# A change to a kernel

A Trainium2 kernel in Tile. Each change is traced through the code before it is run; then its result is given, and at the end why.

## The inputs

From the reference program:

~~~python
D_MODEL = 2048
BATCH = 1
SEQ = 512
DEPTH = 1
CHUNK = 64
N_META = 16
SSM_WIDTH = D_MODEL // 2
SSM_GROUP = 16
SSM_GROUPS = SSM_WIDTH // SSM_GROUP
SSM_STATE = 64
SB_WIDTH = D_MODEL // 2
SB_HEADS = 8
SB_HEAD_DIM = SB_WIDTH // SB_HEADS
Q_BLOCK = 128
IN_WIDTH = 2 * SSM_WIDTH + 4 * SB_WIDTH
DEEPNORM_ALPHA = (2.0 * DEPTH) ** 0.25
DEEPNORM_BETA = (8.0 * DEPTH) ** -0.25
LN_EPS = 1e-5
DT_MIN = 1e-3
DT_MAX = 1e-1
kernel_name = "hybrid_s5_stickbreaking_gated_deepnorm"
~~~

The reference program's inputs, by name, type and shape:

~~~text
x: float32 [1, 512, 2048]
meta_tokens: float32 [16, 2048]
w_in: float32 [1, 2048, 6144]
ssm_lambda_re: float32 [1, 64, 64]
ssm_lambda_im: float32 [1, 64, 64]
ssm_log_dt: float32 [1, 64]
ssm_b_re: float32 [1, 64, 64, 16]
ssm_b_im: float32 [1, 64, 64, 16]
ssm_c_re: float32 [1, 64, 16, 64]
ssm_c_im: float32 [1, 64, 16, 64]
ssm_d: float32 [1, 64, 16]
w_glu: float32 [1, 1024, 2048]
b_glu: float32 [1, 2048]
w_branch_ssm: float32 [1, 1024, 2048]
w_branch_sb: float32 [1, 1024, 2048]
w_gate: float32 [1, 2048, 4096]
b_gate: float32 [1, 4096]
w_out: float32 [1, 2048, 2048]
ln_gain: float32 [1, 2048]
ln_bias: float32 [1, 2048]
~~~

## The kernel

This version passes the check below. Parts that the changes do not touch are left out, as marked.

~~~python
from contextlib import ExitStack
import concourse.bass as bass
import concourse.tile as tile
from concourse import mybir
from concourse._compat import with_exitstack
F32 = mybir.dt.float32
F32R = mybir.dt.float32r
BF16 = mybir.dt.bfloat16
I32 = mybir.dt.int32
ACTF = mybir.ActivationFunctionType
ALU = mybir.AluOpType
PSUM = bass.MemoryType.PSUM
DRAM = bass.MemoryType.DRAM
P = 128
D = 2048
KT = D // P
T = 8
NK = 66
MK = 2
L = T * NK
S = 512
SK = S // T
NM = T * MK
HALF = ((0, 272), (272, L))
LP = 576
NT = 8
NG = 8
HOLD = 7
ALPHA = 2.0 ** 0.25
EPS = 1e-5
RMAGIC = 12582912.0
PIO2 = (1.5703125, 0.000483512878417968750, 3.13855707645416259766e-07, 6.0771005065061922e-11)
@with_exitstack
def kernel_body(
    ctx: ExitStack,
    tc: tile.TileContext,
    xT: bass.AP,
    xr: bass.AP,
    wst: bass.AP,
    lam: bass.AP,
    ldt: bass.AP,
    brep: bass.AP,
# ... lines 43 to 52 left out
):
    nc = tc.nc
    V, A, PE, SP, G = nc.vector, nc.scalar, nc.tensor, nc.sync, nc.gpsimd
    def pool(name, bufs=1, space=None, side=None):
        kw = dict(name=name, bufs=bufs)
        if space is not None:
            kw["space"] = space
        else:
            kw["reuse_waits"] = "tile"
            if side is not None:
                kw["side"] = side
        st = ExitStack()
        p = st.enter_context(tc.tile_pool(**kw))
        return p, st
    dram = ctx.enter_context(tc.tile_pool(name="dram", bufs=1, space=DRAM))
    acc_p = ctx.enter_context(tc.tile_pool(name="acc", bufs=4, space=PSUM))
    aux_p = ctx.enter_context(tc.tile_pool(name="aux", bufs=2, space=PSUM))
    aux2_p = ctx.enter_context(tc.tile_pool(name="aux2", bufs=1, space=PSUM))
    const = ctx.enter_context(tc.tile_pool(name="const", bufs=1))
    top = ctx.enter_context(tc.tile_pool(name="top", bufs=1, side="right"))
    top.tile([P, 24], F32, name="toppad")
    raw_p = ctx.enter_context(tc.tile_pool(name="raw", bufs=3))
    hi_p = ctx.enter_context(tc.tile_pool(name="hi", bufs=3))
    lo_p = ctx.enter_context(tc.tile_pool(name="lo", bufs=3))
    NCH = wst.shape[0]
    use, at_, br_ = list(range(96)), 112, []
    for kind, _ in MIX_ORDER:
        n_ = 4 if kind == "g" else 2
        (use if kind == "g" else br_).extend(range(at_, at_ + n_))
        at_ += n_
    use += list(range(96, 112)) + br_ + list(range(at_, NCH))
    def tt(out, a, b, op, eng=V):
        eng.tensor_tensor(out, a, b, op)
    def split_lo(lo, src, hi):
        tt(lo, src, hi.bitcast(F32), ALU.subtract)
    def aux(two=False):
        if two:
            return aux2_p.tile([P, 1024], F32, name="aux2")
        return aux_p.tile([P, 512], F32, name="aux")
# ... lines 92 to 94 left out
    held = {}
    def load_upto(c):
        while issued[0] <= min(c, NCH - 1):
            t = raw_p.tile([P, 1024], F32, tag="raw", name="raw")
            SP.dma_start(out=t, in_=wst[use[issued[0]]])
            raws[issued[0]] = t
            issued[0] += 1
    def prep_upto(c):
        while prepped[0] <= min(c, NCH - 1):
            i = prepped[0]
            t = raws.pop(i)
            hp, lp = held.get(i, (hi_p, lo_p))
            h = hp.tile([P, 1024], F32R, tag="hi", name="whi")
            lo = lp.tile([P, 1024], F32R, tag="lo", name="wlo")
            A.copy(h, t)
            split_lo(lo, t, h)
            his[i], los[i] = h, lo
            prepped[0] += 1
    def mm3(o, ah, al, bh, bl, start, stop):
        PE.matmul(o, ah, bh, start=start, stop=False)
        PE.matmul(o, ah, bl, start=False, stop=False)
        PE.matmul(o, al, bh, start=False, stop=stop)
    jk = lambda ap, n: ap.rearrange("p (j k) -> p j k", k=n)
    nat = lambda ap: ap.rearrange("p (k j) -> p j k", j=T)
    ud = [dram.tile([P, L], F32, name=f"ud{i}") for i in range(NT)]
    zd = [dram.tile([P, S], F32, name=f"zd{i}") for i in range(NT)]
    gd = [dram.tile([P, S], F32, name=f"gd{i}") for i in range(NT)]
    od = [dram.tile([P, S], F32, name=f"od{i}") for i in range(NT)]
    gtd = [dram.tile([P, S], F32, name=f"gtd{i}") for i in range(2 * KT)]
    sd = [dram.tile([16, NG * 240], F32, name=f"sd{i}") for i in range(NT)]
    pvd = [dram.tile([T, 64, 64], F32, name=f"pvd{r}") for r in range(2)]
# ... lines 126 to 129 left out
    def run_fillers():
        while fillers and fillers[0][0] <= piece[0]:
            fillers.pop(0)[1]()
    def schedule(items):
        fillers.extend((piece[0] + p_, f) for p_, f in items)
        fillers.sort(key=lambda t: t[0])
    def slot(pieces, finish=None, chunks=1, ahead=2):
        c = ctr[0]
        prep_upto(c + chunks - 1 + ahead)
        while pend:
            pend.pop(0)()
        h = [his.pop(c + x) for x in range(chunks)]
        lo = [los.pop(c + x) for x in range(chunks)]
        if chunks == 1:
            h, lo = h[0], lo[0]
        for k, f in enumerate(pieces):
            if k == 5 and ahead:
                load_upto(c + chunks - 1 + ahead + 3)
            run_fillers()
            f(h, lo)
            piece[0] += 1
        ctr[0] += chunks
        if finish is not None:
            pend.append(finish)
    with tc.manual_schedule():
        xp, x_st = pool("x", side="left")
        xp.tile([P, 48], F32, name="xpad")
        Xh = xp.tile([P, KT, LP], F32R, name="Xh")
        Xl = xp.tile([P, KT, LP], F32R, name="Xl")
        cp, c_st = pool("ssmc", side="right")
        ma, ma_st = pool("mainA", side="right")
        tp, t_st = pool("tmp", side="right")
        lr = tp.tile([P, P], F32, name="lr")
        li = tp.tile([P, P], F32, name="li")
        dt = tp.tile([P, P], F32, name="dt")
        xts = {}
        def load_x(c, n):
            xt = tp.tile([P, 2, L], F32, tag="xt", bufs=4, name="xt")
            SP.dma_start(out=xt[:, 0:n, :], in_=xT[:, c:c + n, :])
            xts[c] = xt[:, 0:n, :], n
            for e in range(1, n):
                xts[c + e] = xt[:, e:e + 1, :], 0
        def split_x(c):
            x, n = xts[c]
            r = x[:, 0, :].rearrange("p (j k) -> p j k", k=NK)[:, :, MK:NK]
            h, lo = jk(Xh[:, c, NM:L], SK), jk(Xl[:, c, NM:L], SK)
            A.copy(h, r)
            if n:
                m = x.rearrange("p c (j k) -> p c j k", k=NK)[:, :, :, 0:MK]
                mh_, ml_ = (t[:, c:c + n, 0:NM].rearrange("p c (j k) -> p c j k", k=MK) for t in (Xh, Xl))
                A.copy(mh_, m)
            split_lo(lo, r, h)
            if n:
                split_lo(ml_, m, mh_)
        held[3] = (tp, tp)
        first, last_ = slice(0, 256), slice(256, 1024)
        def load_part(c, cs_):
            if c not in raws:
                raws[c] = raw_p.tile([P, 1024], F32, tag="raw", name="raw")
            SP.dma_start(out=raws[c][:, cs_], in_=wst[c][:, cs_])
        def prep_part(c, cs_):
            if c not in his:
                his[c] = hi_p.tile([P, 1024], F32R, tag="hi", name="whi")
                los[c] = lo_p.tile([P, 1024], F32R, tag="lo", name="wlo")
            A.copy(his[c][:, cs_], raws[c][:, cs_])
            split_lo(los[c][:, cs_], raws[c][:, cs_], his[c][:, cs_])
        load_x(0, 1)
        load_part(0, first)
# ... lines 198 to 202 left out
        load_x(4, 2)
        for t_, src in ((dt, ldt), (lr, lam[0]), (li, lam[1])):
            SP.dma_start(out=t_, in_=src)
        load_x(6, 2)
# ... lines 207 to 213 left out
        ident = const.tile([P, P], F32, name="ident")
        sgn2 = const.tile([P, 2], F32, name="sgn2")
        sgn, nsgn = sgn2[:, 0:1], sgn2[:, 1:2]
        bg = const.tile([P, 16], F32, name="bg")
        bga = const.tile([P, 32], F32, name="bga")
        masku = const.tile([P, P], F32, name="masku")
        maskl = const.tile([P, P], F32, name="maskl")
        def load_const():
            SP.dma_start(out=ident, in_=cid)
            SP.dma_start(out=sgn2, in_=csgn)
            SP.dma_start(out=bg, in_=bglu)
            SP.dma_start(out=bga, in_=bgate)
            SP.dma_start(out=masku, in_=cmask)
        one = const.tile([P, 1], F32, name="one")
        G.memset(one, 1.0)
        nt_ = [0]
        def tmp(e, tag="g"):
            nt_[0] += 1
            return tp.tile([P, P], F32, tag="ds" + tag, bufs=11 if tag == "v" else 6, name=f"ds{nt_[0]}")
        def ts(o, a, s1, s2, op0, op1, e=V):
            e.tensor_scalar(o, a, s1, s2, op0, op1)
        def stt(o, a, s, b, op0, op1, e=V):
            if e is V:
                e.scalar_tensor_tensor(o, a, s, b, op0, op1)
            else:
                t = tp.tile([P, P], F32, tag="sttg", bufs=2, name="sttg")
                e.tensor_single_scalar(t, a, s, op0)
                tt(o, t, b, op1, e)
        def vexp(o, x0, e, tag):
            x = tmp(e, tag)
            ts(x, x0, -200.0, 100.0, ALU.max, ALU.min, e)
            yield
            n = tmp(e, tag)
            ts(n, x, 1.4426950408889634, RMAGIC, ALU.mult, ALU.add, e)
            yield
            ts(n, n, -RMAGIC, 0.0, ALU.add, ALU.add, e)
            yield
            r = tmp(e, tag)
            stt(r, n, -0.693359375, x, ALU.mult, ALU.add, e)
            yield
            stt(r, n, 2.12194440e-4, r, ALU.mult, ALU.add, e)
            yield
            q = tmp(e, tag)
            ts(q, r, 1.0 / 5040, 0.0, ALU.mult, ALU.add, e)
            yield
            for k, c in enumerate((1.0 / 720, 1.0 / 120, 1.0 / 24, 1.0 / 6, 0.5, 1.0)):
                stt(q, q, c, r, ALU.add, ALU.mult, e)
                yield
            n1 = tmp(e, tag)
            ts(n1, n, -126.0, 127.0, ALU.max, ALU.min, e)
            yield
            n2 = tmp(e, tag)
            tt(n2, n, n1, ALU.subtract, e)
            yield
            ts(n2, n2, -126.0, 127.0, ALU.max, ALU.min, e)
            yield
            s1 = tp.tile([P, P], I32, tag="ib", bufs=4, name="s1")
            ts(s1, n1, 127.0, 8388608.0, ALU.add, ALU.mult, e)
            yield
            s2 = tp.tile([P, P], I32, tag="ib", bufs=4, name="s2")
            ts(s2, n2, 127.0, 8388608.0, ALU.add, ALU.mult, e)
            yield
            stt(q, q, 1.0, s1.bitcast(F32), ALU.add, ALU.mult, e)
            yield
            tt(o, q, s2.bitcast(F32), ALU.mult, e)
            yield
        def vsincos(so, co, th, e, tag):
            n = tmp(e, tag)
            ts(n, th, 0.6366197723675814, RMAGIC, ALU.mult, ALU.add, e)
            yield
            ts(n, n, -RMAGIC, 0.0, ALU.add, ALU.add, e)
# ... lines 285 to 307 left out
            c = tmp(e, tag)
            ts(c, z, 2.443315711809948e-5, -1.388731625493765e-3, ALU.mult, ALU.add, e)
            yield
            tt(s, s, z, ALU.mult, e)
# ... lines 312 to 321 left out
            yield
            ts(c, c, 1.0, 0.0, ALU.add, ALU.add, e)
            yield
            m = tmp(e, tag)
            ts(m, n, 0.25, RMAGIC, ALU.mult, ALU.add, e)
            yield
            ts(m, m, -RMAGIC, 0.0, ALU.add, ALU.add, e)
            yield
            stt(m, m, -4.0, n, ALU.mult, ALU.add, e)
# ... lines 331 to 337 left out
            al = tmp(e, tag)
            ts(al, m2, 4.0, 0.0, ALU.is_equal, ALU.add, e)
            yield
            stt(al, m2, 0.0, al, ALU.is_equal, ALU.subtract, e)
# ... lines 342 to 357 left out
        def cmul(orr, oi, ar, ai, br, bi, shape, e):
# ... lines 359 to 363 left out
            if e not in cmt:
                if e is G:
                    cmt[e] = [hs[:, 256 * (k % 2):256 * (k % 2 + 1)] for k in range(4)]
                else:
                    t = [tp.tile([P, 2, L], F32, tag="xt", bufs=4, name=f"cmv{k}") for k in range(2)]
# ... lines 369 to 379 left out
        def power_table(tr, ti, n, w, e):
            m = 1
            while m < n:
                c = min(m, n - m)
                yield from cmul(
                    tr[:, m + 1:m + 1 + c, :], ti[:, m + 1:m + 1 + c, :],
                    tr[:, 1:1 + c, :], ti[:, 1:1 + c, :],
                    tr[:, m:m + 1, :].to_broadcast([P, c, w]),
                    ti[:, m:m + 1, :].to_broadcast([P, c, w]),
                    [P, c, w], e,
                )
                m += c
        mag = tp.tile([P, P], F32, name="mag")
        sn = tp.tile([P, P], F32, name="sn")
        cs = tp.tile([P, P], F32, name="cs")
        th = tp.tile([P, P], F32, name="th")
        be1 = cp.tile([P, T, 64], F32, name="be1")
        be2 = cp.tile([P, T, 64], F32, name="be2")
        frc = cp.tile([P, 64, 2], F32, name="frc")
        fic = cp.tile([P, 64, 2], F32, name="fic")
        mg8 = cp.tile([P, 64], F32, name="mg8")
        ebr = cp.tile([P, T, 64], F32, name="ebr")
        ebi = cp.tile([P, T, 64], F32, name="ebi")
        ear = cp.tile([P, 9, 64], F32, name="ear")
        eai = cp.tile([P, 9, 64], F32, name="eai")
        d0 = cp.tile([P, NG, NK], F32, name="d0")
        ut = cp.tile([P, NG * NK + 64], F32, name="ut")
        hs = cp.tile([P, NG * NK + 64], F32, name="hs")
        zer = tp.tile([16, 112], F32, name="zer")
        def params_a():
            yield from vexp(dt, dt, G, "g")
            tt(mag, lr, dt, ALU.mult, G)
            tt(th, li, dt, ALU.mult, G)
        def params_v():
            gens = [vsincos(sn, cs, th, V, "v"), vexp(mag, mag, V, "m")]
            while gens:
                for g in list(gens):
                    try:
                        next(g)
                    except StopIteration:
                        gens.remove(g)
                yield
        def params_g():
            tt(mg8, mag[:, 0:64], mag[:, 0:64], ALU.mult, G)
            tt(mg8, mg8, mg8, ALU.mult, G)
            tt(mg8, mg8, mg8, ALU.mult, G)
            yield from params_e()
        def params_w():
            pwr = tp.tile([P, T + 1, P], F32, name="pwr")
            pwi = tp.tile([P, T + 1, P], F32, name="pwi")
            V.memset(pwr[:, 0, :], 1.0)
            V.memset(pwi[:, 0, :], 0.0)
            tt(pwr[:, 1, :], mag, cs, ALU.mult)
            tt(pwi[:, 1, :], mag, sn, ALU.mult)
            yield
            den, d2, rden, nr, e1, e2 = (tmp(V, "m") for _ in range(6))
            fr = tp.tile([P, P], F32, name="fr")
            fi = tp.tile([P, P], F32, name="fi")
            tt(den, lr, lr, ALU.mult)
            tt(d2, li, li, ALU.mult)
            tt(den, den, d2, ALU.add)
            yield
            V.reciprocal(rden, den)
            ts(nr, pwr[:, 1, :], -1.0, 0.0, ALU.add, ALU.add)
            yield
            tt(fr, nr, lr, ALU.mult)
            tt(e1, pwi[:, 1, :], li, ALU.mult)
            tt(fi, pwi[:, 1, :], lr, ALU.mult)
            tt(e2, nr, li, ALU.mult)
            yield
            tt(fr, fr, e1, ALU.add)
# ... lines 451 to 453 left out
            yield
            yield from power_table(pwr, pwi, T, P, V)
            A.activation(be1, pwr[:, 0:T, 0:64], ACTF.Copy, scale=sgn)
            A.activation(be2, pwi[:, 0:T, 0:64], ACTF.Copy, scale=-1.0)
            A.copy(frc[:, :, 0], fr[:, 0:64])
            A.activation(fic[:, :, 0], fi[:, 0:64], ACTF.Copy, scale=nsgn)
            yield
            f4 = tmp(V, "m")[:, 0:64]
            yield from cmul(frc[:, :, 1], f4, fr[:, 0:64], fi[:, 0:64], pwr[:, 4, 0:64], pwi[:, 4, 0:64], [P, 64], V)
            A.activation(fic[:, :, 1], f4, ACTF.Copy, scale=nsgn)
            yield
            pvt = tp.tile([P, 2, L], F32, tag="xt", bufs=4, name="pvt")
            pvr, pvi = (pvt[0:64, k, 0:512].rearrange("p (a b) -> p a b", b=64) for k in range(2))
            yield from cmul(
                pvr, pvi, pwr[0:64, 1:T + 1, 64:128], pwi[0:64, 1:T + 1, 64:128],
                fr[0:64, None, 64:128].to_broadcast([64, T, 64]),
# ... lines 470 to 474 left out
        def params_e():
            u0r, u0i = tmp(G)[:, 0:64], tmp(G)[:, 0:64]
            G.tensor_copy(u0r, cs[:, 0:64])
            ts(u0i, sn[:, 0:64], sgn, 0.0, ALU.mult, ALU.add, G)
            for step in range(6):
                if step == 3:
                    G.tensor_copy(ebr[:, 1, :], u0r)
                    G.tensor_copy(ebi[:, 1, :], u0i)
                u1r, u1i = tmp(G)[:, 0:64], tmp(G)[:, 0:64]
                yield from cmul(u1r, u1i, u0r, u0i, u0r, u0i, [P, 64], G)
                u0r, u0i = u1r, u1i
            G.tensor_copy(ear[:, 1, :], u0r)
            G.tensor_copy(eai[:, 1, :], u0i)
            yield from power_table(ebr, ebi, T - 1, 64, G)
            yield from power_table(ear, eai, 8, 64, G)
        def drain(g):
            for _ in g:
                pass
        G.memset(zer, 0.0)
        G.memset(d0, 0.0)
        G.memset(ut[:, NG * NK:], 0.0)
        G.memset(hs[:, NG * NK:], 0.0)
        for t_, v_ in ((ebr, 1.0), (ebi, 0.0), (ear, 1.0), (eai, 0.0)):
            G.memset(t_[:, 0, :], v_)
        def steps(g, at, end, n):
            def one_(g=g):
                next(g, None)
            return [(at + ((end - at) * k) // n, one_) for k in range(n)] + [(end, lambda: drain(g))]
        gv_, gw_ = params_v(), params_w()
        pvt_ = []
        def store_pv():
            for src, dst in pvt_:
                SP.dma_start(out=dst.rearrange("j g p -> g j p"), in_=src)
        schedule(
            [(18, lambda: [SP.dma_start(out=sd[i].rearrange("c (g t) -> c g t", t=240)[:, :, 0:112],
                                            in_=zer[:, None, :].to_broadcast([16, NG, 112]))
                           for i in range(NT)])]
            + [(2, lambda: drain(params_a())), (3, lambda: ts(maskl, masku, -1.0, 1.0, ALU.mult, ALU.add, G))]
            + steps(gv_, 19, 35, 40)
            + [(35, lambda: drain(params_g()))]
            + steps(gw_, 35, 60, 37)
            + [(61, store_pv)]
        )
        mp = None
        def open_main():
            nonlocal mp
            t_st.close()
            mp, st = pool("mainB", side="right")
            at = []
            for nm in ("h", "l"):
                at.append(mp.tile([P, 5, 256], F32R, name=f"at{nm}"))
            return st, at
        def tb(nm, shape, dt_=F32, bufs=1):
            return mp.tile(shape, dt_, tag=nm, bufs=bufs, name=nm)
        def ta(nm, shape, dt_=F32, bufs=1):
            return ma.tile(shape, dt_, tag=nm, bufs=bufs, name=nm)
        tiles = [{} for _ in range(NT)]
        def ssm_load(i):
            gs = slice(NG * i, NG * (i + 1))
            W = tiles[i]
            def f1():
                pp = tb("X1", [P, 2, NG, 64])
                W["pr"], W["pi"] = pp[:, 0], pp[:, 1]
                for r in range(2):
                    SP.dma_start(
                        out=pp[:, r].rearrange("p g q -> p (g q)"),
                        in_=bass.AP(pvd[r].tensor, pvd[r].offset + NG * 64 * i, [[4096, T], [0, 16], [1, NG * 64]]),
                    )
            def f2():
                bb_ = tb("X2", [P, 2, NG, 64])
                W["br"], W["bi"] = bb_[:, 0], bb_[:, 1]
                W["dd"] = tb("dd", [32, NG, 16])
                SP.dma_start(out=W["dd"], in_=dsk[:, gs, :])
                SP.dma_start(out=bb_, in_=brep[:, :, gs, :])
                cb = tb("cb", [P, 4, NG, 16])
                SP.dma_start(out=cb, in_=cbst[:, :, gs, :])
                for k, nm in enumerate(("c1", "c2", "b1", "b2")):
                    W[nm] = cb[:, k]
            def f3():
                ec = W["ec"] = tb("ec", [P, NG, 72])
                es = W["es"] = tb("es", [P, NG, 72])
                t1, t2 = tb("tA", [P, NG, 72]), tb("tB", [P, NG, 72])
                sh = [P, NG, 9, 8]
                v4 = lambda t: t.rearrange("p g (a b) -> p g a b", b=8)
                va = lambda t: t[:, :, gs].rearrange("p a g -> p g a")[:, :, :, None].to_broadcast(sh)
                vb = lambda t: t[:, :, gs].rearrange("p b g -> p g b")[:, :, None, :].to_broadcast(sh)
                tt(v4(t1), va(ear), vb(ebr), ALU.mult)
                tt(v4(t2), va(eai), vb(ebi), ALU.mult)
                tt(ec, t1, t2, ALU.subtract)
                t3, t4 = tb("tA", [P, NG, 72]), tb("tB", [P, NG, 72])
                tt(v4(t3), va(ear), vb(ebi), ALU.mult)
                tt(v4(t4), va(eai), vb(ebr), ALU.mult)
                tt(es, t3, t4, ALU.add)
            return f1, f2, f3
        def ssm_stages(i):
            gs = slice(NG * i, NG * (i + 1))
            W = tiles[i]
            def s0():
                SP.dma_start(
                    out=ut[:, 0:NG * NK],
                    in_=bass.AP(ud[i].tensor, ud[i].offset, [[NK, T], [L, P], [1, NK]]),
                )
            def s1():
                vt = W["vt"] = tb("vt", [P, NG, 2, 64])
                t1, t2 = tb("tA", [P, NG, 64]), tb("tB", [P, NG, 64])
                tt(t1, W["pr"], W["br"], ALU.mult)
                tt(t2, W["pi"], W["bi"], ALU.mult)
                tt(vt[:, :, 0, :], t1, t2, ALU.subtract)
                t3, t4 = tb("tA", [P, NG, 64]), tb("tB", [P, NG, 64])
                tt(t3, W["pr"], W["bi"], ALU.mult)
                tt(t4, W["pi"], W["br"], ALU.mult)
                tt(vt[:, :, 1, :], t3, t4, ALU.add)
            def s1b():
                bb = W["bb"] = tb("bb", [P, NG, 2, 16])
                t5 = tb("tA", [P, NG, 2, 16])
                sh = [P, NG, 2, 16]
                tt(bb, W["b1"][:, :, None, :].to_broadcast(sh), frc[:, gs, :, None].to_broadcast(sh), ALU.mult)
                tt(t5, W["b2"][:, :, None, :].to_broadcast(sh), fic[:, gs, :, None].to_broadcast(sh), ALU.mult)
                tt(bb, bb, t5, ALU.add)
                dd = W["dd"]
                tt(dd, dd, ident[0:32, None, 0:16].to_broadcast([32, NG, 16]), ALU.mult)
            def s2(k):
                def f():
                    if k == 0:
                        W["ot"] = tb("ot", [P, NG, T, 16])
                        W["o2"] = tb("X1", [P, NG, T, 16])
                    if k < 2:
                        o, c, b = ((W["ot"], "c1", be1), (W["o2"], "c2", be2))[k]
                        tt(
                            o,
                            W[c][:, :, None, :].to_broadcast([P, NG, T, 16]),
                            b[:, :, gs].rearrange("p t g -> p g t")[:, :, :, None].to_broadcast([P, NG, T, 16]),
                            ALU.mult,
                        )
                    else:
                        tt(W["ot"], W["ot"], W["o2"], ALU.add)
                return f
            def s3():
                r = aux(True)
                rv = r[0:32, 0:512].rearrange("p (g t) -> p g t", t=64)
                for g in range(NG):
                    PE.matmul(
                        rv[:, g, :], W["bb"][:, g].rearrange("p v c -> p (v c)"),
                        W["ot"][:, g, 0:4].rearrange("p t c -> p (t c)"),
                        start=True, stop=True,
                    )
                W["rv"] = rv
            def s3b():
                rv = W["rv"]
                sev = tb("X1", [32, NG, 64])
                A.copy(sev[:, :, 16:64], rv[:, :, 16:64])
                tt(sev[:, :, 0:16], rv[:, :, 0:16], W["dd"], ALU.add)
                A.dma_start(
                    out=bass.AP(sd[i].tensor, sd[i].offset + 112, [[64, 2], [240, 16 * NG], [1, 64]]),
                    in_=sev.rearrange("p g t -> p (g t)"),
                )
            def s4():
                W["mt"] = tb("X2", [P, NG, P])
                SP.dma_start(
                    out=W["mt"],
                    in_=bass.AP(sd[i].tensor, sd[i].offset,
                                [[16, T], [NG * 240, 16], [240, NG], [1, P]]),
                )
                A.copy(d0[:, :, 1:NK], mg8[:, gs, None].to_broadcast([P, NG, NK - 1]))
            def s5():
                vp = aux(True).rearrange("p (g t) -> p g t", t=P)
                for g in range(NG):
                    PE.matmul(
                        vp[:, g, 0:NK], W["vt"][:, g].rearrange("p r q -> p (r q)"),
                        ut[:, g * NK:g * NK + NK], start=True, stop=True,
                    )
                W["vp"] = vp
            def s5a():
                vp = W["vp"]
                ec, es = W["ec"][:, :, 0:NK], W["es"][:, :, 0:NK]
                w1, w2 = tb("tA", [P, NG, NK]), tb("tB", [P, NG, NK])
                tt(w1, vp[:, :, 0:NK], ec, ALU.mult)
                tt(w2[0:64], vp[64:128, :, 0:NK], es[0:64], ALU.mult)
                tt(w2[64:128], vp[0:64, :, 0:NK], es[64:128], ALU.mult)
                W["w"] = (w1, w2)
            def s5b():
                w1, w2 = W["w"]
                tt(w1, w1, w2, ALU.add)
                zz = W["zz"] = tb("zz", [P, NG, NK])
                fl = lambda t: t.rearrange("p g k -> p (g k)")
                V.tensor_tensor_scan(fl(zz), fl(d0), fl(w1), 0.0, ALU.mult, ALU.add)
            def s5c():
                ec, es, zz = W["ec"][:, :, 0:NK], W["es"][:, :, 0:NK], W["zz"]
                hv = hs[:, 0:NG * NK].rearrange("p (g k) -> p g k", k=NK)
                h2 = tb("tB", [P, NG, NK])
                tt(h2[0:64], zz[64:128], es[0:64], ALU.mult)
                tt(h2[64:128], zz[0:64], es[64:128], ALU.mult)
                h1 = tb("tA", [P, NG, NK])
                tt(h1, zz, ec, ALU.mult)
                tt(hv, h1, h2, ALU.subtract)
            def s7():
                yp = aux(True).rearrange("p (g t) -> p g t", t=P)
                for g in range(NG):
                    PE.matmul(
                        yp[:, g, 0:SK], W["ot"][:, g].rearrange("p t c -> p (t c)"),
                        hs[:, g * NK + MK - 1:g * NK + MK - 1 + SK], start=True, stop=False,
                    )
                    PE.matmul(
                        yp[:, g, 0:SK], W["mt"][:, g, :],
                        ut[:, g * NK + MK:g * NK + MK + SK], start=False, stop=True,
                    )
                W["yp"] = yp
            def s7b():
                y = W["y"] = tb("zz", [P, NG, SK])
                A.copy(y, W["yp"][:, :, 0:SK])
            def s8():
                y = W["y"]
                t1 = tb("tA", [P, NG, SK])
                tt(t1, y, y, ALU.mult)
                V.tensor_scalar(t1, t1, 0.044715, 1.0, ALU.mult, ALU.add)
                tt(t1, t1, y, ALU.mult)
                sg = W["sg"] = tb("tB", [P, NG, SK])
                A.activation(sg, t1, ACTF.Sigmoid, scale=1.5957691216057308)
            def s9():
                z = tb("tA", [P, NG, SK])
                tt(z, W["y"], W["sg"], ALU.mult)
                A.dma_start(
                    out=bass.AP(zd[i].tensor, zd[i].offset, [[SK, T], [S, P], [1, SK]]),
                    in_=z.rearrange("p g k -> p (g k)"),
                )
            a = [(13, s1), (16, s1b), (20, s2(0)), (24, s2(1)), (26, s2(2)), (34, s3), (36, s3b), (39, s4)]
            if i == 0:
                a = [(24, s1), (27, s1b), (29, s2(0)), (31, s2(1)), (33, s2(2)), (37, s3), (39, s3b), (42, s4)]
            return [(0, s0)] + a + [
                (50, s5), (52, s5a), (55, s5b), (57, s5c), (66, s7), (69, s7b), (71, s8), (74, s9)]
        SCALE = 1.0 / float(P) ** 0.5
        NKEY = [16 + 128 * (b + 1) for b in range(4)]
        KOFF = [0, 144, 416, 816]
        heads = {}
        def att_stages(h):
            hd = heads[h]
            W = {}
            ev = []
            def evac(dst, src):
                A.copy(dst[0], src)
                ev.append((dst, src))
            def evb():
                for dst, src in ev:
                    split_lo(dst[1], src, dst[0])
                ev.clear()
            def v1():
                vp = aux()
                for m in range(4):
                    PE.transpose(vp[:, m * P:(m + 1) * P], hd["vT"][:, 16 + m * P:16 + (m + 1) * P], ident)
                vh = W["vh"] = tb("vh", [P, 5, P], F32R)
                vl = W["vl"] = tb("vl", [P, 5, P], F32R)
                v4 = vp.rearrange("p (m d) -> p m d", d=P)
                evac([vh[:, 1:5, :], vl[:, 1:5, :]], v4)
            def v0():
                vp = aux()[0:16, 0:128]
                PE.transpose(vp, hd["vT"][:, 0:16], ident)
                evac([W["vh"][0:16, 0, :], W["vl"][0:16, 0, :]], vp)
                W["A"] = tb("Aall", [P, 1344])
            def zblk(b):
                def f():
                    n = NKEY[b]
                    qs = slice(128 * b, 128 * (b + 1))
                    cuts = [(0, 264), (264, 264)] if b == 3 else [(0, max(n, 256))]
                    sg = tb("sg", [P, L])
                    kp = tb("kp", [P, L], F32, 2)
                    for k0, kn in cuts:
                        o = aux()[:, 0:kn]
                        ks = slice(k0, k0 + kn)
                        PE.matmul(o, hd["qh"][:, qs], hd["kh"][:, ks], start=True, stop=False)
                        PE.matmul(o, hd["qh"][:, qs], hd["kl"][:, ks], start=False, stop=False)
                        PE.matmul(o, hd["ql"][:, qs], hd["kh"][:, ks], start=False, stop=True)
                        kn = min(kn, n - k0)
                        A.activation(kp[:, k0:k0 + kn], o[:, 0:kn], ACTF.Sigmoid, scale=-SCALE)
                        A.activation(sg[:, k0:k0 + kn], o[:, 0:kn], ACTF.Sigmoid, scale=SCALE)
                    W[b] = sg, kp
                return f
            def zb(b):
                def f():
                    n = NKEY[b]
                    sg, kp = W.pop(b)
                    ab = W["A"][:, KOFF[b]:KOFF[b] + n]
                    V.memset(ab[:, n - 1:n], 1.0)
                    dg = slice(n - 128, n)
                    tt(kp[:, dg], kp[:, dg], masku, ALU.max)
                    V.tensor_tensor_scan(
                        ab[:, 0:n - 1][:, ::-1], kp[:, 1:n][:, ::-1], one.to_broadcast([P, n - 1]), 1.0,
                        ALU.mult, ALU.mult,
                    )
                    tt(sg[:, dg], sg[:, dg], maskl, ALU.mult)
                    tt(ab, ab, sg[:, 0:n], ALU.mult)
                return f
            def trA(o, b, m):
                k0 = KOFF[b] + (0 if m == 0 else 16 + 128 * (m - 1))
                kn = 16 if m == 0 else 128
                PE.transpose(o, W["A"][:, k0:k0 + kn], ident)
            def t01():
                ps = aux()
                trA(ps[:, 0:128], 0, 1)
                trA(ps[:, 128:256], 1, 1)
                trA(ps[:, 256:384], 1, 2)
                evac([t[:, 1, :] for t in at], ps[:, 0:256])
                evac([t[:, 4, 128:256] for t in at], ps[:, 256:384])
            def t0():
                ps = aux()
                for b in range(4):
                    trA(ps[0:16, 128 * b:128 * (b + 1)], b, 0)
                evac([t[0:16, 2, :] for t in at], ps[0:16, 0:256])
                evac([t[0:16, 0, :] for t in at], ps[0:16, 256:512])
            def t23a():
                ps = aux()
                for m in (1, 2):
                    for b in (2, 3):
                        o = 256 * (m - 1) + 128 * (b - 2)
                        trA(ps[:, o:o + 128], b, m)
                evac([t[:, 1:3, :] for t in at], ps.rearrange("p (m q) -> p m q", q=256))
            def t23b():
                ps = aux()
                trA(ps[:, 0:128], 2, 3)
                trA(ps[:, 128:256], 3, 3)
                trA(ps[:, 256:384], 3, 4)
                evac([t[:, 3, :] for t in at], ps[:, 0:256])
                evac([t[:, 4, 128:256] for t in at], ps[:, 256:384])
            def av(hb):
                def f():
                    o = aux()
                    keys = [(0, 2), (1, 1), (2, 4)] if hb == 0 else [(m, m) for m in range(5)]
                    for x, (m, sl) in enumerate(keys):
                        r = slice(0, 16) if m == 0 else slice(0, P)
                        mm3(o[:, 0:256], W["vh"][r, m, :], W["vl"][r, m, :], at[0][r, sl, :], at[1][r, sl, :],
                            x == 0, x == len(keys) - 1)
                    W["o"] = o
                return f
            def avb(hb):
                def f():
                    o = W["o"]
                    if hb == 0:
                        W["og"] = ta("gsig", [P, S])
                    ks = slice(32 * hb, 32 * (hb + 1))
                    tt(jk(W["og"], SK)[:, :, ks], nat(o[:, 0:256]), jk(hd["gs"], SK)[:, :, ks], ALU.mult)
                    if hb == 1:
                        A.dma_start(out=od[h], in_=W["og"])
                return f
# ... lines 817 to 819 left out
        def new_acc():
            return acc_p.tile([P, 512], F32, name="acc")
        def unit_full(finish, ahead=2):
            aa = [new_acc() for _ in range(2)]
            for half in range(2):
                def mk(kk, half=half):
                    def f(h, lo):
                        c = 8 * half + kk
                        ws = slice(kk * P, (kk + 1) * P)
                        for e, (x0, x1) in enumerate(HALF):
                            mm3(aa[e][:, 0:x1 - x0], h[:, ws], lo[:, ws], Xh[:, c, x0:x1], Xl[:, c, x0:x1],
                                c == 0, c == KT - 1)
                    return f
                slot([mk(kk) for kk in range(8)], (lambda: finish(aa)) if half else None, ahead=ahead)
        def unit_real(finish):
            a = new_acc()
            for half in range(2):
                def mk(kk, half=half):
                    def f(h, lo):
                        c = 8 * half + kk
                        ws = slice(kk * P, (kk + 1) * P)
                        mm3(a, h[:, ws], lo[:, ws], Xh[:, c, NM:L], Xl[:, c, NM:L],
                            c == 0, c == KT - 1)
                    return f
                slot([mk(kk) for kk in range(8)], (lambda: finish(a)) if half else None)
        def parts(t, aa):
            n = t[:, NM:L].rearrange("p (k j) -> p j k", j=T)
            yield n[:, 0:4, :], jk(aa[0][:, NM:272], SK)
            yield n[:, 4:8, :], jk(aa[1][:, 0:256], SK)
            yield t[:, 0:NM].rearrange("p (k j) -> p j k", j=T), jk(aa[0][:, 0:NM], MK)
        late = [lambda c=c: split_x(c) for c in range(1, KT)]
        early = []
        def unit_pair(fa, fb):
            acs = [[new_acc() for _ in range(2)] for _ in range(2)]
            for half in range(2):
                def mk(kk, half=half):
                    def f(h, lo):
                        c = 8 * half + kk
                        ws = slice(kk * P, (kk + 1) * P)
                        for x in range(2):
                            for e, (x0, x1) in enumerate(HALF):
                                mm3(acs[x][e][:, 0:x1 - x0], h[x][:, ws], lo[x][:, ws],
                                    Xh[:, c, x0:x1], Xl[:, c, x0:x1], c == 0, c == KT - 1)
                    return f
                slot([mk(kk) for kk in range(8)], (lambda: (fa(acs[0]), fb(acs[1]))) if half else None,
                     chunks=2, ahead=0)
        schedule([(k, lambda c=c: load_x(c, 2)) for k, c in ((2, 8), (3, 10), (4, 12), (6, 14))]
                 + [(max(c - 2, 0), late[c - 1]) for c in range(2, KT)]
                 + [(0, lambda: load_upto(2)), (1, lambda: load_upto(3)), (2, load_const), (5, lambda: prep_upto(2)),
                    (6, lambda: prep_upto(3)), (9, lambda: load_upto(5)), (11, lambda: prep_upto(4)),
                    (13, lambda: load_upto(7)), (14, lambda: prep_upto(5))])
        at = None
        for i in range(NT):
            def fin_u(aa, i=i):
                u = ta("us", [P, L])
                uj = jk(u, NK)[:, ::-1, :]
                A.copy(uj[:, 0:4, MK:NK], jk(aa[0][:, NM:272], SK))
                A.copy(uj[:, 4:8, MK:NK], jk(aa[1][:, 0:256], SK))
                A.copy(uj[:, :, 0:MK], jk(aa[0][:, 0:NM], MK))
                A.dma_start(out=ud[i], in_=u)
            def fin_g(a, i=i):
                t = ta("gsig", [P, S])
                A.activation(t, a, ACTF.Sigmoid)
                g_ = ta("gs", [P, S], F32, 2)
                tt(g_, a, t, ALU.mult)
                heads.setdefault(i, {})["gs"] = g_
            def fin_v(aa, i=i):
                v = ta("vT", [P, L])
                for d, a in parts(v, aa):
                    A.copy(d, a)
                heads.setdefault(i, {})["vT"] = v
            def fin_k(aa, i=i):
                kh, kl = ta("kh", [P, L], F32R), ta("kl", [P, L], F32R)
                for (d, a), (l_, _) in zip(parts(kh, aa), parts(kl, aa)):
                    A.copy(d, a)
                    split_lo(l_, a, d)
                heads[i]["kh"], heads[i]["kl"] = kh, kl
            def fin_q(a, i=i):
                qh, ql = ta("qh", [P, S], F32R), ta("ql", [P, S], F32R)
                A.copy(nat(qh), jk(a, SK))
                split_lo(nat(ql), jk(a, SK), nat(qh))
                heads[i]["qh"], heads[i]["ql"] = qh, ql
            if i == 0:
                unit_pair(fin_u, fin_v)
                unit_real(fin_g)
            else:
                unit_full(fin_u)
                unit_real(fin_g)
                unit_full(fin_v)
            unit_full(fin_k)
            unit_real(fin_q)
            run_fillers()
            assert not fillers, fillers
            if i == 0:
                mb_st, at = open_main()
                f1, f2, f3 = ssm_load(0)
                schedule([(3, f2), (4, f1), (46, f3), (17, lambda: [V.tensor_copy(a[:, 4, 0:128], d0[:, 0:2, 0:64]) for a in at])])
            schedule(ssm_stages(i) + att_stages(i))
            if i < NT - 1:
                f1, f2, f3 = ssm_load(i + 1)
                schedule([(45, f1), (61, f3), (72, f2)])
        def fin_gs(a, j):
            t = zst["p"].tile([P, S], F32, tag="gsg", bufs=2, name="gsg") if zst else ta("us", [P, L])[:, 0:S]
            A.activation(t, a, ACTF.Sigmoid)
            tt(t, a, t, ALU.mult)
            A.dma_start(out=gd[j], in_=t)
        zst = {}
        def load_z(j):
            if not zst:
                mb_st.close()
                ma_st.close()
                c_st.close()
                zst["so"], zst["so_st"] = pool("so", side="right")
                zst["p"], zst["st"] = pool("z", side="right")
                zst["h"] = zst["p"].tile([P, NT, S], F32R, name="zh")
                zst["l"] = zst["p"].tile([P, NT, S], F32R, name="zl")
            t = zst["p"].tile([P, S], F32, tag="zt", bufs=1, name="zt")
            SP.dma_start(out=t, in_=zd[j])
            A.copy(zst["h"][:, j, :], t)
            split_lo(zst["l"][:, j, :], t, zst["h"][:, j, :])
        schedule([(80 + 6 * j, lambda j=j: load_z(j)) for j in range(NT)])
        for j in range(NT):
            unit_real(lambda a, j=j: fin_gs(a, j))
# ... lines 943 to 945 left out
        sh_ = zst["so"].tile([P, NT, S], F32R, name="sh")
        sl_ = zst["so"].tile([P, NT, S], F32R, name="sl")
        tmpl = lambda nm, b=1: zst["p"].tile([P, S], F32, tag=nm, bufs=b, name=nm)
        def fin_gate(a, j):
            t = tmpl("gsg", 2)
            A.activation(t, a, ACTF.Sigmoid, bias=bga[:, j:j + 1])
            A.dma_start(out=gtd[j], in_=t)
# ... lines 953 to 959 left out
        mh = mp_.tile([P, KT, S], F32R, name="mh")
        ml = mp_.tile([P, KT, S], F32R, name="ml")
        ohp, oh_st = pool("oh", side="left")
        oh_ = ohp.tile([P, NT, S], F32R, name="oh")
        ol_ = ohp.tile([P, NT, S], F32R, name="ol")
        def unit_act(src, finish):
            a = new_acc()
            def mk(kk):
                def f(h, lo):
                    ws = slice(kk * P, (kk + 1) * P)
                    mm3(a, h[:, ws], lo[:, ws], src[0][:, kk, :], src[1][:, kk, :], kk == 0, kk == 7)
                return f
            slot([mk(kk) for kk in range(8)], lambda: finish(a))
        hold = {}
        def fin_ga(a, j):
            hold["a"] = a
            hold["t2"] = tmpl("zt")
            SP.dma_start(out=hold["t2"], in_=gd[j])
        def fin_gb(a, j):
            t = tmpl("gsg", 2)
            A.activation(t, a, ACTF.Sigmoid, bias=bg[:, 8 + j:9 + j])
            t1 = tmpl("gsg", 2)
            V.scalar_tensor_tensor(t1, hold["a"], bg[:, j:j + 1], t, ALU.add, ALU.mult)
            tt(t1, t1, hold["t2"], ALU.mult)
            A.copy(sh_[:, j, :], t1)
            split_lo(sl_[:, j, :], t1, sh_[:, j, :])
        def load_o(j):
            t = ohp.tile([P, S], F32, tag="otl", bufs=1, name="otl")
            SP.dma_start(out=t, in_=od[j])
            A.copy(oh_[:, j, :], t)
            split_lo(ol_[:, j, :], t, oh_[:, j, :])
        schedule([(12 + 12 * j, lambda j=j: load_o(j)) for j in range(NT)])
        for j in range(NT):
            unit_act((zh, zl), lambda a, j=j: fin_ga(a, j))
# ... lines 994 to 998 left out
        def load_gates(j):
            g = gts[j] = ctp.tile([P, 2, S], F32, tag="gt", bufs=3, name="gt")
            for e in range(2):
                SP.dma_start(out=g[:, e, :], in_=gtd[KT * e + j])
        def fin_ys(a, j):
            g = gts[j]
            tt(g[:, 0, :], a, g[:, 0, :], ALU.mult)
        def fin_yb(a, j):
            g = gts.pop(j)
            tt(g[:, 1, :], a, g[:, 1, :], ALU.mult)
            tt(g[:, 0, :], g[:, 0, :], g[:, 1, :], ALU.add)
            A.copy(mh[:, j, :], g[:, 0, :])
            split_lo(ml[:, j, :], g[:, 0, :], mh[:, j, :])
        load_gates(0)
        load_gates(1)
        schedule([(16 * j - 10, lambda j=j: load_gates(j)) for j in range(2, KT)])
        for j in range(KT):
            unit_act((sh_, sl_), lambda a, j=j: fin_ys(a, j))
# ... lines 1017 to 1029 left out
        xs = [fp.tile([P, D], F32, name=f"xs{t}") for t in range(4)]
        bs = [fp.tile([P, 4, 6], F32, name=f"bs{t}") for t in range(4)]
        gain = fp.tile([P, D], F32, name="gain")
        bias = fp.tile([P, D], F32, name="bias")
        xro, oro = xr.rearrange("(k j) d -> j k d", j=T), out[0].rearrange("(k j) d -> j k d", j=T)
        def load_xs(t):
            for y in range(2):
                SP.dma_start(out=xs[t][SK * y:SK * (y + 1), :], in_=xro[2 * t + y])
# ... lines 1038 to 1040 left out
        wu = fp.tile([P, 1], F32, name="wu")
        def fin_out(a, n, t):
            ns = slice(512 * n, 512 * (n + 1))
            V.scalar_tensor_tensor(xs[t][:, ns], xs[t][:, ns], ALPHA, a, ALU.mult, ALU.add)
        def stats(n, t):
            V.bn_stats(bs[t][:, n, :], xs[t][:, 512 * n:512 * (n + 1)])
        def ln(t):
            ag = fp.tile([P, 2], F32, tag="ag", bufs=2, name="ag")
            V.bn_aggr(ag, bs[t].rearrange("p n s -> p (n s)"))
            v = fp.tile([P, 1], F32, tag="v", bufs=2, name="v")
            V.tensor_scalar(v, ag[:, 1:2], EPS, 0.0, ALU.add, ALU.add)
            sq_ = fp.tile([P, 1], F32, tag="sq", bufs=2, name="sq_")
            A.activation(sq_, v, ACTF.Sqrt)
            r = fp.tile([P, 1], F32, tag="r", bufs=2, name="r")
            e = fp.tile([P, 1], F32, tag="e", bufs=2, name="e")
# ... lines 1056 to 1066 left out
            for k, c_ in enumerate(cols):
# ... lines 1068 to 1071 left out
                for y in range(2):
                    (A if t == 3 and y else SP).dma_start(out=oro[2 * t + y][:, d], in_=xs[t][SK * y:SK * (y + 1), d])
        def out_piece(aa, t, e, q, x=None):
            def f(h, lo):
                if x is not None:
                    h, lo = h[x], lo[x]
                c = 2 * q + e
                ws = slice(512 * e, 512 * (e + 1))
                ts_ = slice(P * t, P * (t + 1))
                mm3(aa[t], mh[:, c, ts_], ml[:, c, ts_], h[:, ws], lo[:, ws], c == 0, c == KT - 1)
            return f
        for n in range(4):
# ... lines 1084 to 1088 left out
            for q in range(8 if n < 3 else 8 - HOLD):
                def fin(n=n, aa=aa):
                    for t in range(4):
                        fin_out(aa[t], n, t)
                        stats(n, t)
# ... lines 1094 to 1101 left out
        lo = [los.pop(c + x) for x in range(HOLD)]
# ... lines 1103 to 1109 left out
MIX_ORDER = []
# ... lines 1111 to 1127 left out
def kernel(x, meta_tokens, w_in, ssm_lambda_re, ssm_lambda_im, ssm_log_dt,
# ... lines 1129 to 1139 left out
    def units(w):
        k, m = w.shape
        return w.reshape(k // 1024, 8, P, m // P, P).transpose(3, 0, 2, 1, 4).reshape(m // P, k // 1024, P, 1024)
# ... lines 1143 to 1170 left out
    rep = lambda a: np.tile(a.transpose(2, 0, 1), (T, 1, 1))
# ... lines 1172 to 1187 left out
    args = [nc.dram_tensor(k, a.shape, _mybir.dt.from_np(a.dtype), kind="ExternalInput").ap() for k, a in arrays.items()]
    args.append(nc.dram_tensor("out", (1, S, D), F32, kind="ExternalOutput").ap())
# ... lines 1190 to 1194 left out
~~~

## The check

Each version is built for the chip and then run in the instruction-level simulator with its race detector on. The run must end, and the outputs must be finite and agree with the reference within bounds. A version can fail by a data race, a semaphore race, a deadlock, NaN or inf, wrong values, a read of memory that it has not written, or a refusal by the build. The simulator fills memory that was never written with NaN and refuses most reads of bytes that still belong to an earlier tile. Tile gives a tile its slot at its first write; tiles of one tag take their slots in the order in which the code first writes them, while other ready work may be reordered; a deadlock over slots is found when the kernel is built.

## Change 1, to the kernel above

~~~diff
--- before.py
+++ after.py
@@ -21,7 +21,7 @@
 S = 512
 SK = S // T
 NM = T * MK
-HALF = ((0, 272), (272, L))
+HALF = ((0, 256), (256, L))
 LP = 576
 NT = 8
 NG = 8
@@ -172,11 +172,11 @@
         def split_x(c):
             x, n = xts[c]
             r = x[:, 0, :].rearrange("p (j k) -> p j k", k=NK)[:, :, MK:NK]
-            h, lo = jk(Xh[:, c, NM:L], SK), jk(Xl[:, c, NM:L], SK)
+            h, lo = jk(Xh[:, c, 0:S], SK), jk(Xl[:, c, 0:S], SK)
             A.copy(h, r)
             if n:
                 m = x.rearrange("p c (j k) -> p c j k", k=NK)[:, :, :, 0:MK]
-                mh_, ml_ = (t[:, c:c + n, 0:NM].rearrange("p c (j k) -> p c j k", k=MK) for t in (Xh, Xl))
+                mh_, ml_ = (t[:, c:c + n, S:L].rearrange("p c (j k) -> p c j k", k=MK) for t in (Xh, Xl))
                 A.copy(mh_, m)
             split_lo(lo, r, h)
             if n:
@@ -407,9 +407,10 @@
         hs = cp.tile([P, NG * NK + 64], F32, name="hs")
         zer = tp.tile([16, 112], F32, name="zer")
         def params_a():
-            yield from vexp(dt, dt, G, "g")
-            tt(mag, lr, dt, ALU.mult, G)
-            tt(th, li, dt, ALU.mult, G)
+            yield from vexp(dt, dt, V, "m")
+            tt(mag, lr, dt, ALU.mult)
+            tt(th, li, dt, ALU.mult)
+            yield
         def params_v():
             gens = [vsincos(sn, cs, th, V, "v"), vexp(mag, mag, V, "m")]
             while gens:
@@ -509,11 +510,12 @@
             [(18, lambda: [SP.dma_start(out=sd[i].rearrange("c (g t) -> c g t", t=240)[:, :, 0:112],
                                             in_=zer[:, None, :].to_broadcast([16, NG, 112]))
                            for i in range(NT)])]
-            + [(2, lambda: drain(params_a())), (3, lambda: ts(maskl, masku, -1.0, 1.0, ALU.mult, ALU.add, G))]
-            + steps(gv_, 19, 35, 40)
-            + [(35, lambda: drain(params_g()))]
-            + steps(gw_, 35, 60, 37)
-            + [(61, store_pv)]
+            + steps(params_a(), 3, 10, 22)
+            + [(7, lambda: ts(maskl, masku, -1.0, 1.0, ALU.mult, ALU.add, G))]
+            + steps(gv_, 10, 26, 52)
+            + [(26, lambda: drain(params_g()))]
+            + steps(gw_, 27, 54, 37)
+            + [(55, store_pv)]
         )
         mp = None
         def open_main():
@@ -697,9 +699,9 @@
                     out=bass.AP(zd[i].tensor, zd[i].offset, [[SK, T], [S, P], [1, SK]]),
                     in_=z.rearrange("p g k -> p (g k)"),
                 )
-            a = [(13, s1), (16, s1b), (20, s2(0)), (24, s2(1)), (26, s2(2)), (34, s3), (36, s3b), (39, s4)]
+            a = [(13, s1), (16, s1b), (20, s2(0)), (24, s2(1)), (26, s2(2)), (38, s3), (40, s3b), (46, s4)]
             if i == 0:
-                a = [(24, s1), (27, s1b), (29, s2(0)), (31, s2(1)), (33, s2(2)), (37, s3), (39, s3b), (42, s4)]
+                a = [(24, s1), (27, s1b), (29, s2(0)), (31, s2(1)), (33, s2(2)), (44, s3), (46, s3b), (52, s4)]
             return [(0, s0)] + a + [
                 (50, s5), (52, s5a), (55, s5b), (57, s5c), (66, s7), (69, s7b), (71, s8), (74, s9)]
         SCALE = 1.0 / float(P) ** 0.5
@@ -838,15 +840,16 @@
                     def f(h, lo):
                         c = 8 * half + kk
                         ws = slice(kk * P, (kk + 1) * P)
-                        mm3(a, h[:, ws], lo[:, ws], Xh[:, c, NM:L], Xl[:, c, NM:L],
+                        mm3(a, h[:, ws], lo[:, ws], Xh[:, c, 0:S], Xl[:, c, 0:S],
                             c == 0, c == KT - 1)
                     return f
                 slot([mk(kk) for kk in range(8)], (lambda: finish(a)) if half else None)
         def parts(t, aa):
-            n = t[:, NM:L].rearrange("p (k j) -> p j k", j=T)
-            yield n[:, 0:4, :], jk(aa[0][:, NM:272], SK)
-            yield n[:, 4:8, :], jk(aa[1][:, 0:256], SK)
-            yield t[:, 0:NM].rearrange("p (k j) -> p j k", j=T), jk(aa[0][:, 0:NM], MK)
+            n = t[:, NM:L].rearrange("p (k j) -> p k j", j=T)
+            kj = lambda ap, n_: ap.rearrange("p (j k) -> p k j", k=n_)
+            yield n[:, :, 0:4], kj(aa[0][:, 0:256], SK)
+            yield n[:, :, 4:8], kj(aa[1][:, 0:256], SK)
+            yield t[:, 0:NM].rearrange("p (k j) -> p k j", j=T), kj(aa[1][:, 256:272], MK)
         late = [lambda c=c: split_x(c) for c in range(1, KT)]
         early = []
         def unit_pair(fa, fb):
@@ -873,9 +876,9 @@
             def fin_u(aa, i=i):
                 u = ta("us", [P, L])
                 uj = jk(u, NK)[:, ::-1, :]
-                A.copy(uj[:, 0:4, MK:NK], jk(aa[0][:, NM:272], SK))
+                A.copy(uj[:, 0:4, MK:NK], jk(aa[0][:, 0:256], SK))
                 A.copy(uj[:, 4:8, MK:NK], jk(aa[1][:, 0:256], SK))
-                A.copy(uj[:, :, 0:MK], jk(aa[0][:, 0:NM], MK))
+                A.copy(uj[:, :, 0:MK], jk(aa[1][:, 256:272], MK))
                 A.dma_start(out=ud[i], in_=u)
             def fin_g(a, i=i):
                 t = ta("gsig", [P, S])
@@ -896,8 +899,10 @@
                 heads[i]["kh"], heads[i]["kl"] = kh, kl
             def fin_q(a, i=i):
                 qh, ql = ta("qh", [P, S], F32R), ta("ql", [P, S], F32R)
-                A.copy(nat(qh), jk(a, SK))
-                split_lo(nat(ql), jk(a, SK), nat(qh))
+                kj = lambda ap: ap.rearrange("p (k j) -> p k j", j=T)
+                ak = a.rearrange("p (j k) -> p k j", k=SK)
+                A.copy(kj(qh), ak)
+                split_lo(kj(ql), ak, kj(qh))
                 heads[i]["qh"], heads[i]["ql"] = qh, ql
             if i == 0:
                 unit_pair(fin_u, fin_v)
~~~

### Trace

1. The diff, hunk by hunk.
- `HALF` becomes (0,256),(256,528). The two accumulators `aa[0]`/`aa[1]` now take 256 and 272 columns.
- `split_x`: real tokens go to columns 0:512 of `Xh`/`Xl`, meta tokens to 512:528.
- `params_a`: the `dt` exponential and two products move from G to V, with tag "dsm" in place of "dsg" and a final yield.
- Schedule: `params_a` in 22 steps over 3..10, `maskl` at 7, `gv_` 10..26, `params_g` at 26, `gw_` 27..54, `store_pv` at 55.
- `ssm_stages`: for i>0, s3/s3b/s4 move to 38/40/46. For i=0 they move to 44/46/52. Tags written: aux2, X1, X2, and buffers `sd[i]`, `d0`.
- `unit_real` reads 0:S. `parts`, `fin_u` and `fin_q` are re-indexed.

2. Do the column ranges agree? The `jk` view of 0:512 with k=64 puts j at columns 64j. `aa[0]` holds columns 0:256, so j=0..3. `aa[1]` holds 256:528: its 0:256 is j=4..7 and its 256:272 is meta, 8 j by 2 k. An accumulator tile is [P,512] F32, 2048 bytes, one bank. The Trainium skill's PSUM page limits one matmul output to one bank, and 272 columns fit. `split_x` writes S:L = 16 columns per chunk from m, shape (c, 8, 2), which matches. The printed users of `Xh` (`unit_full`, `unit_pair`, `unit_real`) all take the new order. The layout is consistent.

3. `parts`: n is (p,64,8). n[:, :, 0:4] is (p,64,4), and `kj(aa[0][:, 0:256], SK)` is (p,64,4). For meta, t[:,0:16] gives (p,2,8), and `kj(aa[1][:, 256:272], MK)` gives (p,2,8). Every one of t's 528 columns is written. In `fin_u`, uj[:,0:4,MK:NK] is (p,4,64) against `jk(aa[0][:, 0:256], SK)` (p,4,64), and the meta copy is (p,8,2) on both sides. All shapes close.

4. `fin_q`: does the local `kj` differ from `nat`? Both are "p (k j) -> p j k" with j=T, and `ak` equals `jk(a, SK)`. Nothing changes in value.

5. `params_a` on V: does "dsm" with 6 slots suffice? `vexp` takes x, n, r, q, n1, n2, which is six. It yields 19 times, plus one more, so 20 yields fit in 22 steps, with a drain at 10. The `gv_` entry at 10 is appended later and the sort is stable, so `th` and `mag` are issued first. The second `vexp` reuses slots whose readers all precede it. `dt`, `lr`, `li` are loaded before the pieces begin, so V waits on no SP entry that sits behind V work. Closed.

6. `maskl` at 7 reads `masku`, whose load is in `load_const` at 2. `params_g` at 26 follows the drain of `gv_` at 26, again by list order. `gw_` starts at 27. Its "xt" tiles (`pvt` and the `cmv` pair) come after the last `split_x` at 13. The body of `cmul` is partly left out, and its printed allocation is unaffected. `store_pv` at 55 follows the drain at 54; the lines filling `pvt_` are left out. The i=0 projection pass has 64 pieces, so no filler is left for the assert.

7. Now the ssm stages, by tag. X1 has `bufs=1` (the default of `tb`). Its tiles are `pp` (f1 of `ssm_load`), `o2` (s2(0)) and `sev` (s3b). For i=1 and later: o2 at 24, last read at 26, sev at 40, then the next `pp` from `schedule([(45, f1), (61, f3), (72, f2)])`. The order is o2, sev, pp, with 40 before 45. That is clean.

8. For i=0, does the same order hold? Both `schedule` calls come after `open_main` with piece[0]=64, so they share a base. Entries: s2(1) at 31 writes o2; s2(2) at 33 reads it last; f1 of i=1 at 45; s3b at 46. The absolute pieces are 109 for f1 and 110 for s3b. `run_fillers` pops in key order, so `pp` of tile 1 is first written before `sev` of tile 0. Before the change s3b stood at 39, ahead of 45. The order on X1 is now o2(0), pp(1), sev(0).

9. When is pp(1) released? Its readers are the products `tt(t1, W["pr"], W["br"], ALU.mult)` and its neighbours in s1 of i=1. Iteration i=1 spends 80 pieces in five units, so its stages are scheduled at base 144 and s1 runs at 157. sev(0), at piece 110, has one slot to take and must wait for s1(1). Its writers are `A.copy(sev[:, :, 16:64], ...)` on A and `tt(sev[:, :, 0:16], ...)` on V. On V that second write stands ahead of s1(1) in the code.

10. Could moving s1(1) ahead of sev(0) save it? s1(1) also needs `W["br"]`, which is `bb_` on tag X2, `bufs=1`. X2 order: bb_(0), mt(0) at 52, bb_(1) at 72. bb_(1) needs mt(0) released, so s7(0) must have read mt(0). mt(0) is loaded from `sd[0]`, including the bytes that s3b stores from sev(0), so it depends on that store. The chain is sev(0) → needs pp(1) released → s1(1) → needs bb_(1) → needs mt(0) released → needs mt(0) loaded → needs sev(0) stored. The cycle is closed by data and slots alone, and no reordering of independent work breaks it.

11. Remaining places. aux2 with one buffer: s3 at 44 allocates `rv`, s3b at 46 reads it, s5 at 50 takes the slot next; in order. X2 for i>0: mt at 46, s7 at 66, bb_ at 72; in order. `d0` rewritten by s4 at 52 (i=0) or 46 is read by s5b at 55. mt(0) at 52 precedes s7 at 66. No further fault there.

12. Weighing. The column permutation and the move of `params_a` hold up. The stage shift for i=0 puts s3b one piece behind the next tile's f1 on a single-slot tag, and steps 9 and 10 make that a certain cycle on every schedule. The forecast is a deadlock over the X1 slot, met while the kernel is built, before any value can be compared.

Verdict before the run: it deadlocks (chance of passing: 3 in 100).

### Result

The version deadlocked.

~~~text
DeadlockException: Deadlock detected!
Tile X1_1520 (needed by I-1521, InstTensorCopy from kernel.py::627) is waiting for a slot of tag 'X1' (without tag= or offset=, a tile's tag is its name) of pool 'mainB' (bufs=1); all of that tag's slots are held by X1_1499.
Tile aux2_1560 (needed by I-1561, InstMatmult from kernel.py::644) is waiting for a slot of tag 'aux2' (without tag= or offset=, a tile's tag is its name) of pool 'aux2' (bufs=1); all of that tag's slots are held by aux2_1475.
If the tiles on a line above must be live at the same time, raise bufs= for their tag or give some of them another tag.
  line 1195, in kernel: with _tile.TileContext(nc) as tc:
~~~

## Trying a fix

Steps 8 to 10 found it: `X1_1520` is `sev` of tile 0, `X1_1499` is `pp` of tile 1, and `aux2_1475` is `rv`, unread behind it, which blocks `aux2_1560` of `s5`. `f1` must follow `s3b` at 46; moving `f1` keeps the shifted stages.

~~~diff
--- before.py
+++ after.py
@@ -923,5 +923,5 @@
             if i < NT - 1:
                 f1, f2, f3 = ssm_load(i + 1)
-                schedule([(45, f1), (61, f3), (72, f2)])
+                schedule([(47, f1), (61, f3), (72, f2)])
         def fin_gs(a, j):
             t = zst["p"].tile([P, S], F32, tag="gsg", bufs=2, name="gsg") if zst else ta("us", [P, L])[:, 0:S]
~~~

With `f1` at 47, X1 is written as `o2`, `sev`, then the next `pp` in every iteration, since `s3b` stands at 46 or 40. `pp` is still loaded well before `s1` of the next tile, and `sev` only waits for `o2`. No tile or byte is added. The remaining risk is a fault in the column order or in `params_a` hidden by the build failure; steps 2 to 6 hold, though left-out lines leave some doubt. Chance of passing: 88 in 100.

The patched version passed the check.

The run confirms that with `f1` behind `s3b` the kernel builds and its outputs agree; it was not run on a chip. The patch cures the fault for the check and keeps every shifted stage. It gives up a little prefetch: `pp` is asked for two pieces later, also for tiles whose `s3b` at 40 already preceded 45. The column order and the move of `params_a` passed together, with no run testing either alone.

## Why change 1 failed

The rule that decides the case comes from the check's statement: tiles of one tag are first written in the order in which the code writes them, so the scheduler may not let `sev` overtake `pp`. In the passing kernel `s3b` of tile 0 stood at 39, before `f1` at 45, and that gap alone protected the single slot. Later tiles keep 40 before 45.

On a chip. The build stops while the instructions are being ordered, so no program exists and nothing reaches a chip.

The trace in hindsight. The forecast of a deadlock was right, and steps 8 to 10 decided it. Their numbers recount: 16 pieces in each of four units give base 64, and five more units give 144, with `s1` at 157. The 19 yields of `vexp` plus one also recount. The patched version has the same column permutation and the same move of `params_a`, so its pass bears out the conclusions of steps 2 to 6 for the simulator. Step 4 has a false reason, which the fix section's "steps 2 to 6 hold" passed over: the local `kj` of `fin_q` is "p (k j) -> p k j" while `nat` is "p (k j) -> p j k", and `ak` is "p (j k) -> p k j" while `jk(a, SK)` is "p (j k) -> p j k". The last two axes are swapped on both sides alike, so each element still lands at the same place and only the order of the walk changes. Step 6 leaned on left-out lines of `cmul` and on those filling `pvt_`.

To carry over. When a stage is moved in a piece schedule, list every first write of each single-slot tag it touches, including the next tile's prefetch and the special list for the first tile. If the prefetch now comes before this tile's use, follow whether its readers depend on that use.
